# A change to a kernel

A Trainium2 kernel in Tile for eight cores. Each change is traced through the code before it is run; then its result is given, and at the end why.

## The inputs

From the reference program:

~~~python
D_MODEL = 1024
BATCH = 1
SEQ = 256
DEPTH = 2
CTX_LEN = 256
GRID_W = 64
D_MIX = D_MODEL
RET_DIM = D_MIX // 2
DIFF_DIM = D_MIX - RET_DIM
RET_HEADS = 4
RET_HEAD_DIM = RET_DIM // RET_HEADS
DIFF_HEADS = 4
DIFF_V_HEAD = DIFF_DIM // DIFF_HEADS
DIFF_QK_HEAD = DIFF_V_HEAD // 2
D_PROJ = 4 * RET_DIM + 3 * DIFF_DIM
PROJ_SPLITS = [RET_DIM, 2 * RET_DIM, 3 * RET_DIM, 4 * RET_DIM, 4 * RET_DIM + DIFF_DIM, 4 * RET_DIM + 2 * DIFF_DIM]
CHUNK = 128
Q_BLOCK = 128
D_FF = 2816
N_EXPERTS = 8
TOP_K = 2
N_DENSE = (DEPTH + 1) // 2
N_MOE = DEPTH // 2
ROPE_BASE = 10000.0
EPS = 1e-6
kernel_name = "hymba_retnet_diffattn_moe_prefix_block"
~~~

The reference program's inputs, by name, type and shape, before any split over the cores:

~~~text
x: bfloat16 [1, 256, 1024]
c: bfloat16 [1, 1024]
ctx: bfloat16 [1, 256, 1024]
c_ctx: bfloat16 [1024]
ada_w: bfloat16 [2, 1024, 6144]
ada_b: bfloat16 [2, 6144]
norm1_g: bfloat16 [2, 1024]
norm2_g: bfloat16 [2, 1024]
w_in: bfloat16 [2, 1024, 3584]
ret_decay_fwd: bfloat16 [2, 4]
ret_decay_bwd: bfloat16 [2, 4]
ret_gn_g: bfloat16 [2, 512]
diff_qn_g: bfloat16 [2, 64]
diff_kn_g: bfloat16 [2, 64]
lam_q1: bfloat16 [2, 64]
lam_k1: bfloat16 [2, 64]
lam_q2: bfloat16 [2, 64]
lam_k2: bfloat16 [2, 64]
diff_subln_g: bfloat16 [2, 128]
w_out: bfloat16 [2, 1024, 1024]
ffn_w_gate: bfloat16 [1, 1024, 2816]
ffn_w_up: bfloat16 [1, 1024, 2816]
ffn_w_down: bfloat16 [1, 2816, 1024]
router_w: bfloat16 [1, 1024, 8]
router_b: bfloat16 [1, 8]
moe_w_gate: bfloat16 [1, 8, 1024, 2816]
moe_w_up: bfloat16 [1, 8, 1024, 2816]
moe_w_down: bfloat16 [1, 8, 2816, 1024]
~~~

## The kernel

This version passes the check below. Parts that the changes do not touch are left out, as marked.

~~~python
import math
import ml_dtypes
import numpy as np
import concourse.bass as bass
import concourse.tile as tile
from concourse import mybir
BF = mybir.dt.bfloat16
F16 = mybir.dt.float16
F32 = mybir.dt.float32
I32 = mybir.dt.int32
AF = mybir.ActivationFunctionType
OP = mybir.AluOpType
AX = mybir.AxisListType
GROUPS = [list(range(8))]
EPS = 1e-6
C0 = 128
CX = 64
FB = ((0, 128), (128, 128), (256, 96))
NFE = 22
def input_shard_spec():
    c8 = ("core_a", "core_b", "hbm")
    c4 = ("core_a", "core_b")
    return {
        "ada_w": (None, None, c8),
        "ada_b": (None, c8),
        "ret_decay_fwd": (None, c4),
        "ret_decay_bwd": (None, c4),
        "ret_gn_g": (None, c4),
        "ffn_w_gate": (None, None, c8),
        "ffn_w_up": (None, None, c8),
        "ffn_w_down": (None, c8, None),
        "moe_w_gate": (None, c8, None, None),
        "moe_w_up": (None, c8, None, None),
        "moe_w_down": (None, c8, None, None),
    }
def _tables():
    p = np.arange(128)
    t_key = np.stack([128 * ((p >> 4) & 1) + 16 * (4 * b + (p >> 5)) + (p & 15) for b in range(2)], 1)
    t_sig = t_key.T.reshape(-1)
    inv = 10000.0 ** (-np.arange(16) / 16.0)
    def rope(t):
        ang = np.concatenate([(t // 64)[:, None] * inv, (t % 64)[:, None] * inv], 1)
        ang = np.concatenate([ang] * 4, 1).T
        return np.cos(ang), np.sin(ang)
    rt = np.zeros((128, 128))
    for m in range(128):
        if m % 64 < 32:
            rt[m + 32, m] = -1.0
        else:
            rt[m - 32, m] = 1.0
    j = np.broadcast_to(np.arange(256.0), (128, 256))
    f32c = np.concatenate([rt, j, *rope(t_sig), *rope(np.arange(256))], 1).astype(np.float32)
    percore = np.zeros((8, 128, 784), np.float32)
    for r in range(8):
        s = r % 2
        cq, sq = rope(128 * s + np.arange(128))
        percore[r, :, 2 + r] = 1.0
        percore[r, :, 16:144] = cq
        percore[r, :, 144:272] = sq
        for l, tk in enumerate((p[:, None] + 128 * np.arange(2), t_key)):
            percore[r, :, 272 + 256 * l : 528 + 256 * l] = (128 * s + p[None, None, :] - tk[:, :, None]).reshape(128, 256)
    blk = np.zeros((128, 128))
    blk[:64, :64] = blk[64:, 64:] = 1 / 64
    tri = (p[:, None] < p[None, :]).astype(float)
    f16c = np.concatenate([np.eye(128), blk, tri, np.ones((128, 128))], 1).astype(np.float16)
    return f32c, percore, f16c, np.eye(128).astype(ml_dtypes.bfloat16)
def kernel(tc: tile.TileContext, ins: dict, outs: list) -> None:
    nc = tc.nc
    ve, sc, gp, te, sy = nc.vector, nc.scalar, nc.gpsimd, nc.tensor, nc.sync
    tb_f32, tb_core, tb_f16, tb_bf = _tables()
    d_f32 = nc.inline_tensor(tb_f32, name="tab_f32")
    d_core = nc.inline_tensor(tb_core, name="tab_core")
    d_f16 = nc.inline_tensor(tb_f16, name="tab_f16")
    d_bf = nc.inline_tensor(tb_bf, name="tab_bf")
    pid = nc.partition_id([mybir.EngineType.SP, mybir.EngineType.DVE, mybir.EngineType.PE])
    head = pid // 2
    half = pid % 2
    from contextlib import ExitStack
    with ExitStack() as st:
        cst = st.enter_context(tc.sbuf_pool(name="cst", bufs=1))
        act = st.enter_context(tc.sbuf_pool(name="act", bufs=1))
        wk = st.enter_context(tc.sbuf_pool(name="wk", bufs=1))
        ps = st.enter_context(tc.psum_pool(name="ps", bufs=8))
        big = st.enter_context(tc.sbuf_pool(name="big", bufs=1))
        class Region:
            def __init__(self, lo, hi):
                self.lo, self.hi, self.at = lo, hi, lo
            def tile(self, shape, dt, name):
                n = math.prod(shape[1:]) * mybir.dt.size(dt)
                n = -(-n // 32) * 32
                assert self.at + n <= self.hi, (name, self.at, n, self.hi)
                t = big.tile(list(shape), dt, name=name, offset=self.at)
                self.at += n
                return t
        RB = 45056
        r_wg, r_wu, r_wd = (lambda: Region(0, RB)), (lambda: Region(RB, 2 * RB)), (lambda: Region(2 * RB, 3 * RB))
        S_LO, S_MID, S_HI = 3 * RB, 3 * RB + 27648, 3 * RB + 27648 + 14336
        reg_g, reg_u, reg_d = r_wg(), r_wu(), r_wd()
        s_hi0 = Region(S_MID, S_HI)
        def psum(name, dt=F32):
            return ps.tile([128, 2048 // mybir.dt.size(dt)], dt, name=name, tag="ps")
        def warm(n, behind, N=128):
            w = psum("warm")
            for i in range(n):
                m = te.matmul(w[:, :N], identb[:], identb[:, :N], start=True, stop=True)
                tc.add_manual_dep(m.ins, behind.ins.name, NOSYNC, reason="warm")
                behind = m
        def bc(ap, shape):
            return ap.to_broadcast(shape)
        epsc = cst.tile([128, 1], F32, name="epsc")
        ve.memset(epsc[:], EPS)
        LNEXP, SILU = "natural_log_exp_and_others", "silu_and_others"
        loaded, users = [None], []
        NOSYNC = mybir.DependencyInfo(mybir.DependencyClass.NoSync, mybir.DependencyReason.DATA)
        def table(name):
            t = sc.preload_act_table_set(name)
            for u in users:
                tc.add_manual_dep(t.ins, u, NOSYNC, reason="table")
            users.clear()
            loaded[0] = t.ins.name
        def actv(*a, **k):
            i = sc.activation(*a, **k)
            tc.add_manual_dep(i.ins, loaded[0], NOSYNC, reason="table")
            users.append(i.ins.name)
            return i
        table(LNEXP)
        def rsqrt(out, in_, scale=1.0):
            actv(out, in_, AF.Ln, bias=epsc[: out.shape[0]], scale=scale)
            return actv(out, out, AF.Exp, scale=-0.5)
        def silu_exp(out, x, t, behind=None):
            i = actv(t, x, AF.Exp, scale=-1.0)
            if behind is not None:
                tc.add_manual_dep(i.ins, behind.ins.name, NOSYNC, reason="late")
            gp.tensor_scalar(t, t, 1e30, None, OP.min)
            actv(t, t, AF.Ln, bias=1.0)
            actv(t, t, AF.Exp, scale=-1.0)
            ve.tensor_tensor(out, t, x, OP.mult)
        SYNC = mybir.DependencyInfo(mybir.DependencyClass.Sync, mybir.DependencyReason.DATA)
        loads = {}
        def after(anchor, *starts):
            loads.setdefault(anchor, []).extend(starts)
        def reached(anchor, inst):
            for s in loads.pop(anchor, []):
                tc.add_manual_dep(s().ins, inst.ins.name, SYNC, reason=anchor)
        ada0 = reg_u.tile([128, 8, 768], BF, "ada0")
        xn = reg_u.tile([128, 8, 512], F32, "xn")
        u_mark = reg_u.at
        xrow = reg_u.tile([128, 4, 1024], BF, "xrow")
        identb = cst.tile([128, 128], BF, name="identb")
        for xc, n in ((0, "x"), (1, "ctx")):
# ... lines 151 to 153 left out
        sel12 = cst.tile([128, 24], BF, name="sel12")
        rowa = cst.tile([28, 128], BF, name="rowa")
        rowb = cst.tile([32, 128], BF, name="rowb")
        rowc = cst.tile([8, 128], BF, name="rowc")
# ... lines 158 to 160 left out
        adaw = [ada0, reg_g.tile([128, 8, 768], BF, "ada1")]
        def load_ada(l, k):
            return sy.dma_start(
                out=adaw[l][:, k : k + 2, :],
                in_=ins["ada_w"][l, 128 * k : 128 * k + 256, :].rearrange("(k p) f -> p k f", p=128),
            )
# ... lines 167 to 169 left out
        for l in range(2):
            reg = (reg_g, reg_d)[l]
            win.append(reg.tile([128, 8, 7, 128], BF, f"win{l}"))
            wout.append(reg.tile([128, 8, 1024], BF, f"wout{l}"))
        def load_win(l, k):
            v = ins["w_in"][l].rearrange("(k p) (g h c) -> h k p g c", p=128, g=7, h=4)
            return sy.dma_start(out=win[l][:, k], in_=v[bass.ds(head, 1), k].rearrange("o p g c -> (o p) g c"))
        def load_win_part(k, g):
            v = ins["w_in"][0].rearrange("(k p) (g h c) -> h g p k c", p=128, g=7, h=4)
            src = v[bass.ds(head, 1), g, :, k : k + 4].rearrange("o p k c -> (o p) k c")
            return sy.dma_start(out=win[0][:, k : k + 4, g], in_=src)
        for i, n in ((0, "norm1_g"), (16, "norm2_g")):
            sy.dma_start(out=rowb[i : i + 16, :], in_=ins[n][:, :].rearrange("l (k p) -> (l k) p", p=128))
        for g in (5, 4, 1, 0):
            load_win_part(0, g)
        dec = cst.tile([128, 4], BF, name="dec")
        pcc = cst.tile([128, 784], F32, name="pcc")
        f32c = cst.tile([128, 896], F32, name="f32c")
        f32n = s_hi0.tile([128, 512], F32, "f32n")
        f16c = cst.tile([128, 512], F16, name="f16c")
        ident, blk64, tri, ones16 = (f16c[:, 128 * i : 128 * i + 128] for i in range(4))
        rtmp = Region(S_LO, S_MID)
        lamv = cst.tile([128, 4, 2, 64], BF, name="lamv")
        def load_decay(i, n):
            return sy.dma_start(out=dec[:, i : i + 2], in_=ins[n][:, :].rearrange("l o -> (l o)").partition_broadcast(128))
        def load_row(i, n, c, w):
            return sy.dma_start(out=rowc[i : i + 2, c : c + w], in_=ins[n][:, :])
        def load_lam(i, n):
            return sy.dma_start(out=lamv[:, i, :, :], in_=ins[n][:, :].partition_broadcast(128))
# ... lines 199 to 217 left out
        rbt = cst.tile([128, 8], BF, name="rbt")
        rwt = cst.tile([128, 8, 8], BF, name="rwt")
        def load_wout(l, k):
            return sy.dma_start(
                out=wout[l][:, k : k + 2],
                in_=ins["w_out"][l, 128 * k : 128 * k + 256, :].rearrange("(k p) f -> p k f", p=128),
            )
        d_mark = reg_d.at
        wfg = reg_d.tile([128, 8, 352], BF, "wfg")
        wfu = reg_d.tile([128, 8, 352], BF, "wfu")
        wfd = s_hi0.tile([128, 3, 1024], BF, "wfd")
        def load_ffn(dst, n, k):
            return sy.dma_start(out=dst[:, k : k + 4], in_=ins[n][0, 128 * k : 128 * k + 512, :].rearrange("(k p) f -> p k f", p=128))
        def load_wfd(i):
            f0, fn = FB[i]
            return sy.dma_start(out=wfd[:fn, i, :], in_=ins["ffn_w_down"][0, f0 : f0 + fn, :])
        def load_router():
            sy.dma_start(out=rbt[:], in_=ins["router_b"][0, :].partition_broadcast(128))
            return sy.dma_start(out=rwt[:], in_=ins["router_w"][0].rearrange("(k p) e -> p k e", p=128))
        ru, rg_, rd = r_wu(), r_wg(), r_wd()
        NP = NFE // 2
        wu, wg, wd = [None] * NP, [None] * NP, [None] * NP
        def load_gu(dst, reg, n, f):
            dst[f] = reg.tile([128, 8, 256], BF, f"{n}{f}")
            return sy.dma_start(out=dst[f][:], in_=ins[n][0, 0, :, 256 * f : 256 * f + 256].rearrange("(k p) f -> p k f", p=128))
        def load_wd(f):
            wd[f] = rd.tile([128, 2, 1024], BF, f"wd{f}")
            return sy.dma_start(out=wd[f][:], in_=ins["moe_w_down"][0, 0, 256 * f : 256 * f + 256, :].rearrange("(f p) d -> p f d", p=128))
# ... lines 246 to 266 left out
        def gather(src, shape, dt, name, reg=None):
            sh = [shape[0], 8] + list(shape[1:])
            dst = reg.tile(sh, dt, name) if reg else act.tile(sh, dt, name=name)
            with tc.collective(replica_groups=GROUPS, shared_outs=[dst[:]], sems=1) as cc:
                cc.remote_dma_broadcast_einops(dst[:], src[:], remote_sem=cc.sems[0], repeat="R p f -> S p R f")
                cc.wait_inc(cc.sems[0], 16, acquire=[dst[:]])
            return dst
        def gather_h(srcs, nx, name, regs, pieces):
            dst = [reg.tile([128, 8 * nx, 8, 32], F16, f"{name}{n}") for n, reg in enumerate(regs)]
            flat = []
            for d, src, n in zip(dst, srcs, pieces):
                m = 8 * nx // n
                flat += [(d[:, m * i : m * i + m], src.rearrange("p (a j) -> p a j", j=32)[:, m * i : m * i + m]) for i in range(n)]
            with tc.collective(replica_groups=GROUPS, shared_outs=[d[:] for d in dst], sems=len(flat)) as cc:
                for i, (d, src) in enumerate(flat):
                    cc.remote_dma_broadcast_einops(d, src, remote_sem=cc.sems[i], repeat="R p a j -> S p a R j")
                for i, (d, _) in enumerate(flat):
                    cc.wait_inc(cc.sems[i], 16, acquire=[d])
            return [lambda k, d=d: d[:, nx * k : nx * k + nx].rearrange("p x S j -> p (x S j)") for d in dst]
        def gather_t(src, name, reg):
            dst = reg.tile([128, 8, 8, 32], F16, name)
            sv = src.rearrange("p (a j) -> p a j", j=32)
            with tc.collective(replica_groups=GROUPS, shared_outs=[dst[:]], sems=2) as cc:
                for i in range(2):
                    cc.remote_dma_broadcast_einops(
                        dst[:, 4 * i : 4 * i + 4], sv[:, 4 * i : 4 * i + 4], remote_sem=cc.sems[i], repeat="R p a j -> S p a R j"
                    )
                for i in range(2):
                    cc.wait_inc(cc.sems[i], 16, acquire=[dst[:, 4 * i : 4 * i + 4]])
            return dst[:].rearrange("p k S j -> p k (S j)")
        def alltoall(src, F, name, reg=None, dst=None):
            dst = dst or (reg.tile([128, 8, F], F16, name) if reg else act.tile([128, 8, F], F16, name=name))
            with tc.collective(replica_groups=GROUPS, shared_outs=[dst[:]], sems=1) as cc:
                cc.remote_dma_broadcast_einops(dst[:], src[:], remote_sem=cc.sems[0], rearrange="R p S f -> S p R f")
                cc.wait_inc(cc.sems[0], 16, acquire=[dst[:]])
            return dst
        def ada(l, behind=None):
            mp = psum(f"mp{l}")
            for k in range(8):
                for i in range(6):
                    m = te.matmul(mp[:, 2 * i : 2 * i + 2], adaw[l][:, k, 128 * i : 128 * i + 128], silc[:, k, :], start=(k == i == 0), stop=False)
                    if k == i == 0 and behind:
                        tc.add_manual_dep(m.ins, behind, NOSYNC, reason="late")
            mine = cst.tile([128, 12], F32, name=f"modmine{l}")
            te.matmul(mp[:, 0:12], rowa[:12, :], sel12[:12, 12 * l : 12 * l + 12], start=False, stop=True)
            i = sc.copy(mine[:], mp[:, 0:12])
            reached(f"mod{l}", i)
            return mine
        def ada_gather(l, mine):
            full = gather(mine, [128, 12], F32, f"mod{l}")
            modt[l] = full[:].rearrange("p r (i v) -> p (r i) v", v=2)
        def mod(l, j):
            return modt[l][:, 8 * j : 8 * j + 8, :]
        ab = {}
        def make_ab(l):
            for n, (g, js, jc) in enumerate(((g1[l], 0, 1), (g2[l], 3, 4))):
                a = cst.tile([128, 8, 2], F32, name=f"A{l}{n}")
                i = ve.scalar_tensor_tensor(a[:], mod(l, jc), 1.0, bc(g.unsqueeze(2), [128, 8, 2]), OP.add, OP.mult)
                if n == 0:
                    ab[l, "inst"] = i
                ab[l, n] = (a, mod(l, js))
        order = {}
        def pin(inst):
            e = inst.ins.engine
            if e in order:
                tc.add_manual_dep(inst.ins, order[e], NOSYNC, reason="order")
            order[e] = inst.ins.name
            return inst
        onesb = cst.tile([128, 128], BF, name="onesb")
        ve.memset(onesb[:], 1.0 / 1024)
        one1 = rtmp.tile([128, 128], F32, "one1")
        gp.memset(one1[:], 1.0)
        identf = cst.tile([128, 128], F32, name="identf")
# ... lines 340 to 343 left out
        xsq = rtmp.tile([128, 4], F32, "xsq")
        xr_ = rtmp.tile([128, 4], F32, "xr_")
        dg = rtmp.tile([128, 4, 128], F32, "dg")
        rstx = rtmp.tile([128, 512], F32, "rstx")
        junks = [rtmp.tile([128, 1024], BF, f"junkx{b}") for b in range(2)]
# ... lines 349 to 351 left out
        cola = cst.tile([128, 28], F32, name="cola")
        th = cst.tile([128, 16], F32, name="th")
        silc = cst.tile([128, 8, 2], F16, name="silc")
        def squares(x):
            b = 2 * x
            pin(actv(junks[0][:], xrow[:, b], AF.Square, accum_out=xsq[:, b : b + 1]))
            pin(ve.scalar_tensor_tensor(junks[1][:], xrow[:, b + 1], 1.0, xrow[:, b + 1], OP.mult, OP.mult, accum_out=xsq[:, b + 1 : b + 2]))
        def transposes(x):
            for i in range(2):
                for k in range(4):
                    for b in range(2):
                        pin(te.transpose(
                            xps[x][i][:, 256 * k + 128 * b : 256 * k + 128 * b + 128],
                            xrow[:, 2 * x + b, 128 * (4 * i + k) : 128 * (4 * i + k) + 128],
                            identb[:],
                        ))
        def factors(x):
            bs = slice(2 * x, 2 * x + 2)
            pin(actv(xr_[:, bs], xsq[:, bs], AF.Ln, bias=epsc[:], scale=1.0 / 1024))
            pin(actv(xr_[:, bs], xr_[:, bs], AF.Exp, scale=-0.5))
        def diagonals(x):
            for b in range(2):
                pin(ve.tensor_scalar(dg[:, 2 * x + b], identf[:], xr_[:, 2 * x + b : 2 * x + b + 1], None, OP.mult))
        def spread_factors(x):
            for b in range(2):
                pin(te.matmul(rxp[x][:, 128 * b : 128 * b + 128], one1[:], dg[:, 2 * x + b], start=True, stop=True))
            pin(sc.copy(rstx[:, 256 * x : 256 * x + 256], rxp[x][:, 0:256]))
        def normed(x, i):
            v = xps[x][i][:].rearrange("p (k f) -> p k f", k=4)
            xs = slice(256 * x, 256 * x + 256)
            pin(ve.tensor_tensor(xn[:, 4 * i : 4 * i + 4, xs], v, bc(rstx[:, xs].unsqueeze(1), [128, 4, 256]), OP.mult))
# ... lines 383 to 405 left out
        spread_factors(1)
        mine0 = ada(0, order[mybir.EngineType.PE])
        normed(1, 0)
        normed(1, 1)
        ada_gather(0, mine0)
        xres = act.tile([128, 8, 2, 32], F32, name="xres")
        tpb = psum("tpb", BF)
        warm(30, te.transpose(tpb[:, 0:32], rowb[:], identb[:32, :32]))
        cols = cst.tile([128, 32], F32, name="cols")
        sc.copy(cols[:], tpb[:, 0:32])
        g1 = [cols[:, 8 * l : 8 * l + 8] for l in range(2)]
        g2 = [cols[:, 16 + 8 * l : 24 + 8 * l] for l in range(2)]
        make_ab(0)
        behind = ab[0, "inst"].ins.name
        def late(inst):
            tc.add_manual_dep(inst.ins, behind, NOSYNC, reason="late")
        reg_u.at = u_mark
        h0 = reg_u.tile([128, 8, 512], F16, "h0")
        h0lo = reg_u.tile([128, 8, 512], F16, "h0lo")
        A, B = ab[0, 0]
        h32 = [rtmp.tile([128, 512], F32, f"h32{i}") for i in range(3)]
        def hi_part(k, x):
            xs = slice(256 * x, 256 * x + 256)
            if k % 2 and x:
                pin(ve.tensor_scalar(h0[:, k, xs], xn[:, k, xs], A[:, k, x : x + 1], B[:, k, x : x + 1], OP.mult, OP.add))
            else:
                pin(actv(h0[:, k, xs], xn[:, k, xs], AF.Identity, scale=A[:, k, x : x + 1], bias=B[:, k, x : x + 1]))
        def lo_part(k):
            t = h32[k % 3]
            for x in range(2):
                xs = slice(256 * x, 256 * x + 256)
                pin(ve.tensor_scalar(t[:, xs], xn[:, k, xs], A[:, k, x : x + 1], B[:, k, x : x + 1], OP.mult, OP.add))
            i = gp.tensor_tensor(h0lo[:, k], t[:], h0[:, k], OP.subtract) if k % 2 else pin(ve.tensor_tensor(h0lo[:, k], t[:], h0[:, k], OP.subtract))
            return i.ins.name
        done_lo = 0
# ... lines 441 to 449 left out
        def pool_late(inst):
            tc.add_manual_dep(inst.ins, pool_free, NOSYNC, reason="late")
# ... lines 452 to 458 left out
        lnt = cst.tile([128, 4], F32, name="lnt")
        lg = cst.tile([128, 4], F32, name="lg")
        absd = cst.tile([128, 4], F32, name="absd")
# ... lines 462 to 464 left out
        mn = cst.tile([128, 4], F32, name="mn")
# ... lines 466 to 468 left out
        lgb = cst.tile([128, 4], F32, name="lgb")
        ve.tensor_scalar(lgb[:], lg[:], 256.0, lnks, OP.mult, OP.add)
        nlg = cst.tile([128, 4], F32, name="nlg")
        ve.tensor_scalar(nlg[:], lg[:], -1.0, None, OP.mult)
        kscol = cst.tile([128, 1], F32, name="kscol")
        ve.memset(kscol[:], lnks)
        dtab = [cst.tile([128, 4, 128], F32, name=f"D{l}") for l in range(2)]
        def make_dtab(l, behind):
            D = dtab[l]
# ... lines 478 to 486 left out
            for i in acts:
                tc.add_manual_dep(i.ins, behind, NOSYNC, reason="late")
# ... lines 489 to 492 left out
        nlam = [cst.tile([128, 1], F32, name=f"nlam{l}") for l in range(2)]
        lam_i = [0.8 - 0.6 * float(np.exp(-0.3 * l)) for l in range(2)]
        def make_lam(pin):
            lp = cst.tile([128, 4, 64], F32, name="lp")
            pin(ve.tensor_tensor(lp[:, 0:2], lamv[:, 0], lamv[:, 1], OP.mult))
            pin(ve.tensor_tensor(lp[:, 2:4], lamv[:, 2], lamv[:, 3], OP.mult))
            ls = cst.tile([128, 4], F32, name="ls")
            pin(ve.tensor_reduce(ls[:], lp[:], AX.X, OP.add))
            pin(actv(ls[:], ls[:], AF.Exp))
            for l in range(2):
                ve.scalar_tensor_tensor(nlam[l][:], ls[:, 2 + l : 3 + l], -lam_i[l], ls[:, l : l + 1], OP.add, OP.subtract)
        sclc = cst.tile([128, 8], F32, name="sclc")
        marks = {}
        def make_ropes(behind):
            tpc = psum("tpc", BF)
            i = te.transpose(tpc[:, 0:8], rowc[:], identb[:8, :8])
            marks["tpc"] = i.ins.name
            tc.add_manual_dep(i.ins, behind.ins.name, NOSYNC, reason="late")
            colc = cst.tile([128, 8], F32, name="colc")
            late(ve.tensor_copy(colc[:], tpc[:, 0:8]))
            late(ve.tensor_copy(sclc[:, 0:2], colc[:, 0:2]))
            for l in range(2):
                late(ve.tensor_scalar(sclc[:, 2 + l : 3 + l], colc[:, 2 + l : 3 + l], 1.0 - lam_i[l], None, OP.mult))
            late(ve.tensor_scalar(sclc[:, 4:6], colc[:, 4:6], 0.125, None, OP.mult))
            late(ve.tensor_copy(sclc[:, 6:8], colc[:, 6:8]))
        dtmp = [s_hi0.tile([128, 2, 128], F32, f"dtmp{i}") for i in range(5)]
        make_dtab(0, behind)
        def mixer(l, hk, hlok, hkb, hq, hloq):
            nx = 2 if l == 0 else 1
            nq = 128 * nx
            W = win[l]
            reg = Region(S_LO, S_MID)
            cosk, sink = rope_k[l]
            def mw(shape, dt, name):
                return reg.tile(shape, dt, name + str(l))
# ... lines 528 to 534 left out
            qf = mw([128, 128], F32, "qf")
            room = Region(RB, RB + 28672) if l == 0 else Region(S_LO, reg.at)
            rsk = [mw([128, 512], F32, f"rsk{c}") for c in range(2)]
            rsq = mw([128, 4], F32, "rsq")
            def lw(shape, dt, name):
                return room.tile(shape, dt, name + str(l))
# ... lines 541 to 549 left out
            rq16 = mw([128, 256], F16, "rq16")
            sc.copy(rk16[:], rkp[:])
            sc.copy(rq16[:, :nq], rqp[:, :nq])
            gth = mw([128, 256], F32, "gth")
            sg = mw([128, 256], F32, "sg")
# ... lines 555 to 557 left out
            for k in range(8):
                i = te.matmul(dkp[:], W[:, k, 5], hlok(k), start=False, stop=(k == 7))
                if k == 4 and l == 0:
                    tc.add_manual_dep(i.ins, marks["tpc"], NOSYNC, reason="late")
                te.matmul(dqp[:, :nq], W[:, k, 4], hloq(k), start=False, stop=(k == 7))
            gps = psum("gps")
            for k in range(8):
                i = te.matmul(gps[:, :nq], W[:, k, 3], hq(k), start=(k == 0), stop=(k == 7))
            order = {mybir.EngineType.PE: i.ins.name}
            def pin(inst):
                e = inst.ins.engine
                if e in order:
                    tc.add_manual_dep(inst.ins, order[e], NOSYNC, reason="order")
                order[e] = inst.ins.name
                return inst
            def mm(*a, **k):
                return pin(te.matmul(*a, **k))
            def act_(*a, **k):
                return pin(actv(*a, **k))
            def rsqrt_(out, in_, scale=1.0):
                act_(out, in_, AF.Ln, bias=epsc[:], scale=scale)
                return act_(out, out, AF.Exp, scale=-0.5)
            def keep(n):
                w = psum("warm")
                for _ in range(n):
                    mm(w[:, 0:128], identb[:], identb[:], start=True, stop=True)
# ... lines 584 to 587 left out
            def v_block(b):
                vps[b] = psum("vp")
                for k in range(8):
                    mm(vps[b][:, 0:256], hkb(k, b), W[:, k, 2:7:4, :], start=(k == 0), stop=(k == 7))
            def v_copy(b):
                act_(vr[:, b], vps[b][:, 0:128], AF.Identity, accum_out=vs[:, b : b + 1])
                pin(sc.copy(v16[:, b, 128:256], vps[b][:, 128:256]))
            def v_center(b, n):
                bs = slice(b, b + n)
                pin(ve.scalar_tensor_tensor(v16[:, bs, 0:128], bc(vs[:, bs].unsqueeze(2), [128, n, 128]), -1.0 / 128, vr[:, bs], OP.mult, OP.add))
# ... lines 598 to 632 left out
            act_(rsk[0][:], msk[0][:], AF.Ln, bias=epsc[:], scale=1.0 / 64)
            khi_done = pin(sc.copy(khi[:, 0:256], kf[:]))
            pin(sc.copy(qhi[:, 0:128], qf[:]))
            act_(rsk[0][:], rsk[0][:], AF.Exp, scale=-0.5)
            v_block(1)
# ... lines 638 to 645 left out
            send = act.tile([128, 8, 32 * nx], F16, name=f"mixs{l}")
# ... lines 647 to 650 left out
            nks = [128 * nb for nb in nbs]
            p16 = [(lw if l == 0 else mw)([128, 2, 512], F16, f"p16{x}") for x in xs]
            s32 = [[(lw if l == 0 else mw)([128, nks[x]], F32, f"s32{x}{c}") for c in range(2)] for x in xs]
            stat = mw([128, 16], F32, "stat")
            sums, mx, nmx, rc = (stat[:, 4 * i : 4 * i + 4] for i in range(4))
            sp = {}
            def scores(x):
                q = slice(128 * x, 128 * x + 128)
                sp[x] = [psum("sp"), psum("sp")]
                for qa, ka in ((qhi, khi), (qlo, khi), (qhi, klo)):
                    for c in range(2):
                        pp = slice(64 * c, 64 * c + 64)
                        mm(sp[x][c][:, : nks[x]], qa[pp, q], ka[pp, kks[x]], start=(qa is qhi and ka is khi), stop=(ka is klo))
            def softmax(x):
                for c in range(2):
                    j = 2 * x + c
                    col = lambda t: t[:, j : j + 1]
                    pin(ve.tensor_tensor_reduce(s32[x][c][:], sp[x][c][:, : nks[x]], rsk[c][:, kks[x]], 1.0, -3.0e38, OP.mult, OP.max, col(mx)))
                    pin(ve.tensor_scalar(col(nmx), col(mx), -1.0, col(rsq), OP.mult, OP.mult))
                    act_(p16[x][:, c, : nks[x]], s32[x][c][:], AF.Exp, scale=col(rsq), bias=col(nmx), accum_out=col(sums))
            dg = [[lw([128, 128], F16, f"dg{x}{c}") for c in range(2)] for x in xs]
            def shares(x):
                for c in range(2):
                    j = 2 * x + c
                    pin(ve.reciprocal(rc[:, j : j + 1], sums[:, j : j + 1]))
                    if c:
                        pin(ve.tensor_scalar(dg[x][c][:], ident, rc[:, j : j + 1], nlam[l][:], OP.mult, OP.mult))
                    else:
                        pin(ve.tensor_scalar(dg[x][c][:], ident, rc[:, j : j + 1], None, OP.mult))
            rs, sd, at, ob = {}, {}, {}, {}
            def ret_scores(x):
                rs[x] = psum("rs")
                for b in range(nbs[x]):
                    t = 128 * (k0s[x] + b)
                    mm(rs[x][:, 128 * b : 128 * b + 128], rk16[:, t : t + 128], rq16[:, 128 * x : 128 * x + 128], start=True, stop=True)
            def decays(x):
                nb = nbs[x]
                sd[x] = lw([128, nb, 128], F16, f"sd{x}")
                pin(ve.tensor_tensor(sd[x][:], rs[x][:, : nks[x]].rearrange("p (b q) -> p b q", q=128), dtab[l][:, 0:nb], OP.mult))
            def weights(x):
                at[x] = lw([128, nks[x]], F16, f"atb{x}")
                banks = [psum("at") for _ in range(nbs[x] // 2)]
                for c in range(2):
                    for b in range(nbs[x]):
                        mm(
                            banks[b // 2][:, 128 * (b % 2) : 128 * (b % 2) + 128],
                            p16[x][:, c, 128 * b : 128 * b + 128],
                            dg[x][c][:],
                            start=(c == b % 2 == 0),
                            stop=(c == b % 2 == 1),
                        )
                for i, p in enumerate(banks):
                    pin((sc.copy if i else ve.tensor_copy)(at[x][:, 256 * i : 256 * i + 256], p[:, 0:256]))
            def attended(t, x):
                if t not in ob:
                    ob[t] = psum(f"ob{t}")
                nb = nbs[x]
                for b in range(nb):
                    w = at[x][:, 128 * b : 128 * b + 128] if t else sd[x][:, b]
                    mm(ob[t][:, 128 * x : 128 * x + 128], v16[:, k0s[x] + b, 128 * t : 128 * t + 128], w, start=(b == 0), stop=(b == nb - 1))
            zt, rt_, ss = {}, {}, {}
            def out_z(t):
                zt[t] = lw([128, nq], F32, f"z{t}")
                if t:
                    pin(ve.tensor_scalar(zt[t][:], ob[t][:, :nq], sclc[:, 2 + l : 3 + l], None, OP.mult))
                else:
                    pin(ve.scalar_tensor_tensor(zt[t][:], ob[t][:, :nq], sclc[:, l : l + 1], sg[:, :nq], OP.mult, OP.mult))
            def out_sq(t):
                s2 = lw([128, nq], BF, f"s2{t}")
                act_(s2[:], ob[t][:, :nq], AF.Square)
                ss[t] = psum("oss")
                mm(ss[t][:, :nq], onesb[:], s2[:], start=True, stop=True)
            def out_send(t):
                split = lambda ap: ap.rearrange("p (x S i) -> p x S i", x=nx, S=8)
                i = pin(ve.tensor_tensor(sv[:, t], split(zt[t][:]), split(rt_[t][:]), OP.mult))
                if t:
                    reached(f"mix{l}", i)
# ... lines 728 to 737 left out
            v_block(3)
            keep(24 if nx == 2 else 16)
            v_copy(2)
            v_copy(3)
# ... lines 742 to 761 left out
            out_sq(1)
            keep(30 if nx == 2 else 24)
            pin(ve.tensor_tensor(sg[:, :nq], gth[:, :nq], gps[:, :nq], OP.mult))
            out_z(0)
# ... lines 766 to 788 left out
            def update(ks):
                o = ops[ks.start // 4][:, 0 : 4 * nt].rearrange("p (k x j) -> p k x j", k=4, x=nx)
                tmp = wk.tile([128, 4, nx, 32], F32, name=f"tmpo{l}")
                ve.tensor_tensor(tmp[:], o, bc(mod(l, 2)[:, ks, 0:nx].unsqueeze(3), [128, 4, nx, 32]), OP.mult)
                xr = xres[:, ks, 0:nx]
                return ve.tensor_tensor(xr, xr, tmp[:], OP.add)
            return update, done
        def norm_own(l, n, nx, update, lo=False):
            A, B = ab[l, n]
            T = 32 * nx
            sq = wk.tile([128, 8, 64], BF, name="sqo")
            h = wk.tile([128, 8, 2, 32], F32, name="hown")
            r = wk.tile([128, 64], F32, name="rown")
            o = wk.tile([128, 512], F16, name="own16")[:, : 8 * T]
            o2 = wk.tile([128, 512], F16, name="own16lo")[:, : 8 * T]
# ... lines 804 to 807 left out
            def pin(inst):
                nonlocal last
                if last is not None:
                    tc.add_manual_dep(inst.ins, last, NOSYNC, reason="order")
                last = inst.ins.name
                return inst
# ... lines 814 to 821 left out
            ov, o2v = (t.rearrange("p (k x i) -> p k x i", k=8, x=nx) for t in (o, o2))
            m = 2 if nx == 2 else 4
            for k in range(0, 8, m):
                ks = slice(k, k + m)
# ... lines 826 to 831 left out
                for ks in halves:
                    Bb = bc(B[:, ks, 0:nx].unsqueeze(3), [128, 4, nx, 32])
                    pin(ve.tensor_tensor(h[:, ks, 0:nx], h[:, ks, 0:nx], Bb, OP.add))
                    pin(ve.tensor_tensor(o2v[:, ks], h[:, ks, 0:nx], ov[:, ks], OP.subtract))
            return o, o2, i
        def xq(src):
            return lambda k: src[:, k].rearrange("p (x t) -> p x t", x=2)[:, :, bass.ds(half * 128, 128)]
        update, done = mixer(0, lambda k: h0[:, k], lambda k: h0lo[:, k], lambda k, b: h0[:, k, 128 * b : 128 * b + 128], xq(h0), xq(h0lo))
        mine1 = ada(1, done.ins.name)
        h2, _, done = norm_own(0, 1, 2, update)
        warm(30, done)
        table(SILU)
        reg = Region(S_LO, S_MID)
        (h2a,) = gather_h([h2], 2, "h2all", [reg], (4,))
        ada_gather(1, mine1)
        a16 = reg.tile([128, 3, 512], F16, "affn")
        slf0 = None
        for f, (f0, fn) in enumerate(FB):
            gpm, upm = psum("gpm"), psum("upm")
            for k in range(8):
                for w, pt in ((wfg, gpm), (wfu, upm)):
                    i = te.matmul(pt[:fn, :], w[:, k, f0 : f0 + fn], h2a(k), start=(k == 0), stop=(k == 7))
                    if f == k == 0 and w is wfg:
                        reached("h2", i)
            sl = reg.tile([128, 512], F16, f"slf{f}") if f < 2 else slf0
            slf0 = sl if f == 0 else slf0
            actv(sl[:fn], gpm[:fn, :], AF.Silu)
            ve.tensor_tensor(a16[:fn, f], sl[:fn], upm[:fn, :], OP.mult)
        rreg = Region(S_LO, S_MID)
        yr = [rreg.tile([128, 8, 256], F16, f"yrecv{c}") for c in range(2)]
        with tc.collective(replica_groups=GROUPS, shared_outs=[t[:] for t in yr], sems=2) as cc:
            for c in range(2):
                ys = reg.tile([128, 8, 256], F16, f"ysend{c}")
                for d in range(4):
                    D = 4 * c + d
                    yp = psum("yp")
                    for f, (f0, fn) in enumerate(FB):
                        i = te.matmul(yp[:], wfd[:fn, f, 128 * D : 128 * D + 128], a16[:fn, f], start=(f == 0), stop=(f == 2))
                    for x in range(2):
                        dst = ys[:, :, 64 * d + 32 * x : 64 * d + 32 * x + 32]
                        src = yp[:, 256 * x : 256 * x + 256].rearrange("p (S j) -> p S j", S=8)
                        gate = mod(0, 5)[:, D, x : x + 1]
                        if x:
                            last = ve.tensor_scalar(dst, src, gate, None, OP.mult)
                        else:
                            actv(dst, src, AF.Identity, scale=gate)
                reached(f"y{c}", last)
                cc.remote_dma_broadcast_einops(yr[c][:], ys[:], remote_sem=cc.sems[c], rearrange="R p S f -> S p R f")
                cc.wait_inc(cc.sems[c], 16, acquire=[yr[c][:]])
        table(LNEXP)
        make_ab(1)
        warm(40, i)
        yps = [psum("ysum0"), psum("ysum1")]
        def update(ks):
            c = ks.start // 4
            for r in range(8):
                te.matmul(yps[c][:, 0:256], ident, yr[c][:, r], start=(r == 0), stop=(r == 7))
            xr = xres[:, ks]
            return ve.tensor_tensor(xr, xr, yps[c][:, 0:256].rearrange("p (k x i) -> p k x i", k=4, x=2), OP.add)
        h1, h1lo, done = norm_own(1, 0, 2, update, lo=True)
        warm(40, done)
        s_hi1 = Region(S_MID, S_HI)
        reg_d.at = d_mark
        h1a, h1l = gather_h([h1, h1lo], 2, "h1all", [reg_d, s_hi1], (4, 2))
        def sq_(src):
            return lambda k: src(k)[:, 0:256].rearrange("p (S j) -> p S j", S=8)[:, :, bass.ds(half * 16, 16)]
        update, done = mixer(1, h1a, h1l, lambda k, b: h1a(k)[:, 128 * b : 128 * b + 128], sq_(h1a), sq_(h1l))
        h3, _, done = norm_own(1, 1, 1, update)
        h3_done = done
        warm(30, done)
        table(SILU)
        reg = Region(S_LO, S_MID)
        h3a = gather_t(h3, "h3all", reg)
        lgp = psum("lgp")
        lt = act.tile([128, 2, 8], F32, name="lt")
        for b in range(2):
            for k in range(8):
                i = te.matmul(lgp[:, 8 * b : 8 * b + 8], h3a[:, k, 128 * b : 128 * b + 128], rwt[:, k, :], start=(k == 0), stop=(k == 7))
        htok = reg.tile([128, 2, 1024], F16, "htok")
        for b in range(2):
            for c in range(2):
                hp = psum("hp", F16)
                for k in range(4):
                    te.transpose(hp[:, 128 * k : 128 * k + 128], h3a[:, 4 * c + k, 128 * b : 128 * b + 128], ident)
                sc.copy(htok[:, b, 512 * c : 512 * c + 512], hp[:, 0:512])
        ve.tensor_tensor(lt[:], lgp[:, 0:16].rearrange("p (b e) -> p b e", b=2), bc(rbt[:].unsqueeze(1), [128, 2, 8]), OP.add)
        mx8 = act.tile([128, 2, 8], F32, name="mx8")
        for b in range(2):
            ve.max(mx8[:, b], lt[:, b])
        v1, v2 = mx8[:, :, 0], mx8[:, :, 1]
        le = lt[:, :, bass.ds(pid, 1)].rearrange("p b o -> p (b o)")
        sel16 = act.tile([128, 2], F16, name="sel16")
        ve.tensor_tensor(sel16[:], le, v2, OP.is_ge)
        pop = psum("pop")
        te.matmul(pop[:, 0:1], tri, sel16[:, 0:1], start=True, stop=True)
        te.matmul(pop[:, 1:2], tri, sel16[:, 1:2], start=True, stop=False)
        te.matmul(pop[:, 1:2], ones16, sel16[:, 0:1], start=False, stop=True)
        te.matmul(pop[:, 2:3], ones16, sel16[:, 0:1], start=True, stop=False)
        te.matmul(pop[:, 2:3], ones16, sel16[:, 1:2], start=False, stop=True)
        pos = act.tile([128, 3], F32, name="pos")
        ve.tensor_copy(pos[:], pop[:, 0:3])
        cnt = act.tile([128, 1], I32, name="cnt")
        ve.tensor_copy(cnt[:], pos[:, 2:3])
        sel = act.tile([128, 2], F32, name="sel")
        ve.tensor_copy(sel[:], sel16[:])
        ed = act.tile([128, 2], F32, name="ed")
        gate = act.tile([128, 2], F32, name="gate")
        ve.tensor_tensor(ed[:], v1, v2, OP.add)
        ve.scalar_tensor_tensor(ed[:], ed[:], -0.5, le, OP.mult, OP.add)
        actv(ed[:], ed[:], AF.Tanh)
        ve.tensor_scalar(ed[:], ed[:], 0.5, 0.5, OP.mult, OP.add)
        ve.tensor_tensor(gate[:], ed[:], sel[:], OP.mult)
        zs = [reg.tile([128, 8, 128], F16, f"zsend{c}") for c in range(2)]
        n = C0
        oreg = Region(S_MID, S_HI)
        zr = [oreg.tile([128, 8, 128], F16, f"zrecv{c}") for c in range(2)]
        P, Pg = (reg.tile([128, 2, n], F16, nm) for nm in ("P", "Pg"))
        sla, slb = (reg.tile([128, n], F32, nm) for nm in ("sla", "slb"))
        ae = reg.tile([128, NFE, n], F16, "ae")
        y16 = reg.tile([128, 1024], F16, "ye")
        hs = reg.tile([128, 8, n], F16, "hs")
        pgt = reg.tile([128, 256], F16, "pgt")
        zacc = oreg.tile([128, 8, 256], F16, "zacc")
        aex = oreg.tile([128, NFE, CX], F16, "aex")
        hsx = oreg.tile([128, 8, CX], F16, "hsx")
        yxt = reg.tile([128, 8, CX], F16, "yxt")
        yx = reg.tile([CX, 1024], F16, "yx")
        pgx = oreg.tile([CX, 256], F16, "pgx")
        posx = act.tile([128, 2], F32, name="posx")
        i = gp.memset(zacc[:], 0.0)
        tc.add_manual_dep(i.ins, h3_done.ins.name, NOSYNC, reason="late")
        def one_hot(dst, n, at, weight):
            for b in range(2):
                ve.tensor_scalar(dst[:, b, :n], jrow[:, 0:n], at[:, b : b + 1], weight[:, b : b + 1], OP.is_equal, OP.mult)
        def rows_in(dst, n, at):
            one_hot(P, n, at, sel)
            m = 512 // n
            for k4 in range(0, 8, m):
                hsp = psum("hsp")
                for k in range(k4, k4 + m):
                    for b in range(2):
                        te.matmul(hsp[:, n * (k - k4) : n * (k - k4) + n], htok[:, b, 128 * k : 128 * k + 128], P[:, b, :n], start=(b == 0), stop=(b == 1))
                (ve.tensor_copy if k4 else sc.copy)(dst[:, k4 : k4 + m], hsp[:].rearrange("p (k n) -> p k n", k=m))
        def gate_up(dst, src, n):
            for f in range(NFE):
                eg, eu = psum("eg"), psum("eu")
                for w, pt in ((wg, eg), (wu, eu)):
                    for k in range(8):
                        te.matmul(pt[:, :n], w[f // 2][:, k, 128 * (f % 2) : 128 * (f % 2) + 128], src[:, k], start=(k == 0), stop=(k == 7))
                s_ = (sla, slb)[f % 2]
                actv(s_[:, :n], eg[:, :n], AF.Silu)
                ve.tensor_tensor(dst[:, f], s_[:, :n], eu[:, :n], OP.mult)
        def gates(dst, n, at):
            one_hot(Pg, n, at, gate)
            ptp = psum("ptp", F16)
            for b in range(2):
                te.transpose(ptp[:n, 128 * b : 128 * b + 128], Pg[:, b, :n], ident)
            ve.tensor_copy(dst[:n], ptp[:n, 0:256])
        def down_half(c, yp, fs):
            for f in fs:
                i = te.matmul(yp[:n], ae[:, f], wd[f // 2][:, f % 2, 512 * c : 512 * c + 512], start=(f == 0), stop=(f == NFE - 1))
            return i
        def down_copy(c, yp):
            ve.tensor_copy(y16[:n, 512 * c : 512 * c + 256], yp[:n, 0:256])
            sc.copy(y16[:n, 512 * c + 256 : 512 * c + 512], yp[:n, 256:512])
        def extra_rows():
            rows_in(hsx, CX, posx)
            gate_up(aex, hsx, CX)
            gates(pgx, CX, posx)
            ve.tensor_scalar(posx[:], posx[:], float(-CX), None, OP.add)
            yp = psum("yxp")
            for d in range(8):
                for f in range(NFE):
                    te.matmul(yp[:, CX * d : CX * d + CX], wd[f // 2][:, f % 2, 128 * d : 128 * d + 128], aex[:, f], start=(f == 0), stop=(f == NFE - 1))
            sc.copy(yxt[:], yp[:].rearrange("p (d n) -> p d n", d=8))
            yt = psum("yxt", F16)
            for d in range(8):
                te.transpose(yt[:CX, 128 * d : 128 * d + 128], yxt[:, d], ident)
            ve.tensor_copy(yx[:], yt[:CX, :])
            for d in range(0, 8, 2):
                zp = psum("zxp")
                for e in range(2):
                    te.matmul(zp[:, 256 * e : 256 * e + 256], yx[:, 128 * (d + e) : 128 * (d + e) + 128], pgx[:], start=True, stop=True)
                ve.tensor_tensor(zacc[:, d : d + 2], zacc[:, d : d + 2], zp[:].rearrange("p (d t) -> p d t", d=2), OP.add)
        rows_in(hs, n, pos)
        ve.tensor_scalar(posx[:], pos[:, 0:2], float(-C0), None, OP.add)
        gate_up(ae, hs, n)
        gates(pgt, n, pos)
        yp = [psum("yep0"), psum("yep1")]
        down_half(0, yp[0], range(NFE))
        engines = [mybir.EngineType.PE, mybir.EngineType.Activation, mybir.EngineType.DVE, mybir.EngineType.Pool, mybir.EngineType.SP]
        nrows = nc.values_load(cnt[0:1, 0:1], engines=engines, min_val=0, max_val=256)
        with tc.If(nrows > C0):
            with tc.For_i(C0, nrows, CX):
                extra_rows()
        NF0 = 3
        reg = r_wg()
        x4 = reg.tile([128, 8, 32], BF, "x4")
        orow = [reg.tile([32, 512], BF, f"orow{c}") for c in range(2)]
        oall = [reg.tile([32, 8, 512], BF, f"oall{c}") for c in range(2)]
        ov = outs[0][0].rearrange("(s S i) d -> s i S d", s=2, S=8)
        def finish(c):
            ks = slice(4 * c, 4 * c + 4)
            sp = psum("zsum")
            for r in range(8):
                te.matmul(sp[:, 0:128], ident, zr[c][:, r], start=(r == 0), stop=(r == 7))
            ve.tensor_tensor(x4[:, ks], sp[:, 0:128].rearrange("p (k i) -> p k i", i=32), xres[:, ks, 0, :], OP.add)
            tp = psum("tpo", BF)
            for k in range(4):
                te.transpose(tp[:32, 128 * k : 128 * k + 128], x4[:, 4 * c + k, :], identb[:])
            (ve.tensor_copy if c else sc.copy)(orow[c][:], tp[:32, 0:512])
        def store(c):
            for s in range(2):
                sy.dma_start(out=ov[s][:, :, 512 * c : 512 * c + 512], in_=oall[c][16 * s : 16 * s + 16])
        with tc.collective(replica_groups=GROUPS, shared_outs=[t[:] for t in (*zr, *oall)], sems=4) as cc:
            def send(c):
                cc.remote_dma_broadcast_einops(zr[c][:], zs[c][:], remote_sem=cc.sems[c], rearrange="R p S f -> S p R f")
            def spread(c):
                cc.remote_dma_broadcast_einops(oall[c][:], orow[c][:], remote_sem=cc.sems[2 + c], repeat="R p f -> S p R f")
            def wait(i):
                cc.wait_inc(cc.sems[i], 16, acquire=[(*zr, *oall)[i][:]])
            for c in range(2):
                if c:
                    down_half(1, yp[1], range(NF0, NFE))
                down_copy(c, yp[c])
                zps = [psum("zp") for _ in range(4)]
                for d, zp in enumerate(zps):
                    m = te.matmul(zp[:, 0:256], ident, zacc[:, 4 * c + d], start=True, stop=False)
                if c == 0:
                    m = down_half(1, yp[1], range(NF0))
                for d, zp in enumerate(zps):
                    D = 4 * c + d
                    i = te.matmul(zp[:, 0:256], y16[:n, 128 * D : 128 * D + 128], pgt[:n], start=False, stop=True)
                    tc.add_manual_dep(i.ins, m.ins.name, NOSYNC, reason="order")
                    dst = zs[c][:, :, 32 * d : 32 * d + 32]
                    src = zp[:, 0:256].rearrange("p (S t) -> p S t", S=8)
                    g5 = mod(1, 5)[:, D, 0:1]
                    if d % 2:
                        ve.tensor_scalar(dst, src, g5, None, OP.mult)
                    else:
                        actv(dst, src, AF.Identity, scale=g5)
                send(c)
                if c == 0:
                    wait(0)
            finish(0)
            spread(0)
            wait(1)
            finish(1)
            spread(1)
            wait(2)
            wait(3)
        for c in range(2):
            store(c)
~~~

## The check

Each version is built for the chip and then run in the instruction-level simulator with its race detector on. The run must end, and the outputs must be finite and agree with the reference within bounds. A version can fail by a data race, a semaphore race, a deadlock, NaN or inf, wrong values, a read of memory that it has not written, or a refusal by the build. The simulator fills memory that was never written with NaN and refuses most reads of bytes that still belong to an earlier tile. Tile gives a tile its slot at its first write; tiles of one tag take their slots in the order in which the code first writes them, while other ready work may be reordered; a deadlock over slots is found when the kernel is built.

## Change 1, to the kernel above

~~~diff
--- before.py
+++ after.py
@@ -13,7 +13,7 @@
 AX = mybir.AxisListType
 GROUPS = [list(range(8))]
 EPS = 1e-6
-C0 = 128
+C0 = 64
 CX = 64
 FB = ((0, 128), (128, 128), (256, 96))
 NFE = 22
@@ -991,9 +991,12 @@
             for f in fs:
                 i = te.matmul(yp[:n], ae[:, f], wd[f // 2][:, f % 2, 512 * c : 512 * c + 512], start=(f == 0), stop=(f == NFE - 1))
             return i
-        def down_copy(c, yp):
-            ve.tensor_copy(y16[:n, 512 * c : 512 * c + 256], yp[:n, 0:256])
-            sc.copy(y16[:n, 512 * c + 256 : 512 * c + 512], yp[:n, 256:512])
+        def down_copy(c, yp, behind):
+            for i in (
+                ve.tensor_copy(y16[:n, 512 * c : 512 * c + 256], yp[:n, 0:256]),
+                sc.copy(y16[:n, 512 * c + 256 : 512 * c + 512], yp[:n, 256:512]),
+            ):
+                tc.add_manual_dep(i.ins, behind.ins.name, NOSYNC, reason="order")
         def extra_rows():
             rows_in(hsx, CX, posx)
             gate_up(aex, hsx, CX)
@@ -1053,10 +1056,10 @@
             for c in range(2):
                 if c:
                     down_half(1, yp[1], range(NF0, NFE))
-                down_copy(c, yp[c])
                 zps = [psum("zp") for _ in range(4)]
                 for d, zp in enumerate(zps):
                     m = te.matmul(zp[:, 0:256], ident, zacc[:, 4 * c + d], start=True, stop=False)
+                down_copy(c, yp[c], m)
                 if c == 0:
                     m = down_half(1, yp[1], range(NF0))
                 for d, zp in enumerate(zps):
~~~

### Trace

1. The hunks, in order.
- `C0 = 128` becomes 64. This resizes `P`, `Pg`, `sla`, `slb`, `ae`, `hs` (all through `n = C0`), moves the `posx` offset, the bound of `tc.If(nrows > C0)` and the start of `For_i(C0, nrows, CX)`, and narrows the row slices `[:n]` of `y16`, `yp`, `pgt`.
- `down_copy` takes `behind` and puts a NOSYNC edge on the DVE and ACT copies of `yp` into `y16`.
- `down_copy(c, yp[c])` before the four `zp` tiles is removed.
- `down_copy(c, yp[c], m)` comes after the four `zacc` matmuls. It touches PSUM tag `ps` and the yep0/yep1 banks.

2. Shapes in `rows_in(hs, 64, pos)`. `m = 512 // 64 = 8`, so `range(0, 8, 8)` makes one trip with k4 = 0. Columns run 0:64 for k = 0 up to 448:512 for k = 7, exactly one bank of 512 fp32. The copy is `sc.copy(dst[:, 0:8], ...)` with k=8, n=64, and `hs` is [128, 8, 64], so it matches. Does the `start=True` of group k = 1 damage group k = 0? The Trainium skill's PSUM page says the flag clears written bits over the bank and not data. Group 0 has had both its matmuls (b = 0 and 1) before group 1 begins, so its data stays.

3. Is a tile now too narrow for the extra path, which shares `P`, `Pg`, `sla`, `slb`? `extra_rows` uses `P[:, b, :n]` with n = CX = 64, and `P` is [128, 2, 64]. `sla[:, :64]` is the whole tile. Both fit exactly. Nothing reads column 64 or above.

4. `gate_up(ae, hs, 64)`: `eg[:, :64]`, and `dst[:, f]` is [128, 64] for f = 0, 10 and 21. `ae` has 22 slices of 64, all written by `ve.tensor_tensor(dst[:, f], ...)`. `down_half` uses `ae[:, f]` as a stationary operand of 128 rows and 64 columns, so the output is 64 partitions and goes to `yp[:n]`, 512 columns. This agrees.

5. Are partitions 64 to 127 of `y16` or `pgt` read unwritten? `gates` writes `dst[:64]` from `ptp[:64, 0:256]`. `down_copy` writes `y16[:64]`, columns 512c to 512c+511. The reader is `te.matmul(zp[:, 0:256], y16[:n, 128 * D : ...], pgt[:n], ...)` with n = 64. For c = 0, D is 0..3 and the columns are 0..511; for c = 1, they are 512..1023. Every byte read is written under that name. No NaN enters here.

6. The final accumulate now contracts 64 rows onto a bank first written by a 128-row `ident` matmul. Could the two be different row tiles running at once in one bank? Both start at partition 0, so the 64-row matmul occupies array rows that the 128-row one also holds. They are not disjoint row tiles, and the tensor-engine page says matmuls start and complete in program order. The dense FFN mixes 128 and 96 rows into `yp` likewise. Output covers 128 partitions in both, so the written bits set by the first matmul make the second add.

7. Which rows does the loop process? `pos` is the exclusive count, `posx = pos - 64`. The first part covers positions 0..63 through `one_hot` against `jrow[:, 0:64]`. With nrows = 70: 70 > 64, one trip at index 64, and positions 64..69 map to `posx` 0..5. With nrows = 200: trips at 64, 128, 192; `posx` falls by 64 at each, after `rows_in` and `gates` have read it. At the third trip, position 199 gives 199 - 192 = 7. With nrows = 64, no trip, and all positions 0..63 are served. Negative `posx` matches no column, and unselected tokens carry weight 0. No row is lost or doubled.

8. With 256 tokens and two experts each of eight, the average is 64 rows, so some core must now loop unless every count is exactly 64. Is the body right when it runs? `yxp` takes 8 x 64 = 512 columns. `yxt[:, d]` is [128, 64] and its transpose lands in `yt[:64, 128d:128d+128]`, 1024 fp16 = 2048 bytes. `zp` is `yx` (64 rows) against `pgx` [64, 256], two halves of 256 in a bank, and is added into `zacc[:, d:d+2]`. `zacc` is zeroed before by `gp.memset` and added later by `ident`. fp16 rounding of these terms is of the same kind as that of `y16`.

9. Cores now differ in trip count. Could a fast core write memory a slow one still uses? `zr` occupies the first 4096 bytes of `oreg`, apart from `zacc`, `aex`, `hsx`, `pgx`. `oall` lies over `wg`, read in the loop. A core's `spread(0)` comes after `finish(0)`, which reads `zr[0]` acquired by `wait(0)`; that wait needs all eight sends, and a core's send follows its loop through `zacc`. The overlay is closed by that chain and by `shared_outs`. No collective stands inside the loop.

10. PSUM slots. During the loop only yep0 is held; yep1 has no slot until its first write in `down_half(1, ..., range(NF0))`. The loop therefore has seven slots. At c = 0, yep0 stays live across four `zp` and then yep1: 1 + 4 + 1 = 6 of 8.

11. c = 1: yep1, four old `zp`, and four new ones would be nine with yep0 freed. Is there a cycle? The fourth new one needs an old `zp` released. Its readers are the c = 0 gate operations on DVE and ACT, which need `y16` from `down_copy(0)`. That copy is behind the c = 0 `m`, a `zacc` matmul whose slots are free. Nothing there waits on c = 1. `down_copy(1)` waits behind the c = 1 `m` only. No cycle.

12. Which `m` does the edge name? At both trips it is the last `zacc` matmul, since the reassignment to `down_half(1, ...)` follows the call. The edge has no semaphore, but none of the copy's data comes from that matmul. The real dependency, the last `down_half` write of `yp[c]`, is a tracked read, and `y16` to the final matmul is tracked too. At c = 1 `yp[1]` is finished by `range(NF0, NFE)` with `stop=True` at f = 21 before the copy.

13. Same bank, two readers: DVE takes `yp[:n, 0:256]` and ACT takes 256:512 of one bank. Neither copy orders the other by the new edge, but Tile serializes same-bank pairs of two engines within a tensor.

14. Space falls: `P`, `Pg`, `ae`, `hs`, `sla`, `slb` all shrink, and `oreg` is unchanged. `make_dtab` and `norm_own` are partly left out and untouched.

15. No fault is found. The riskiest new access is the extra-row loop now taken on some cores, closed by the `posx` offset `float(-C0)` paired with `For_i(C0, nrows, CX)` and the per-trip `float(-CX)`. The moved copy is the second, closed by six of eight slots in use. Forecast: the version should pass.

Verdict before the run: it passes the check (chance of passing: 86 in 100).

### Result

The version deadlocked.

~~~text
concourse.bass_interp.DeadlockException: Deadlock detected!
Tile oall0_3107 (needed by I-3109, InstRemoteDMABroadcastHostgenTriggerAnt from kernel.py::1049) is waiting for a slot of tag 'offset=2560 bytes=8192 bufs=1 align_bytes=32' of pool 'big' (bufs=1); live tiles on the bytes of that tag's free slots: moe_w_gate0_1181, moe_w_gate1_1183, moe_w_gate2_1362.
Tile oall1_3108 (needed by I-3109, InstRemoteDMABroadcastHostgenTriggerAnt from kernel.py::1049) is waiting for a slot of tag 'offset=10752 bytes=8192 bufs=1 align_bytes=32' of pool 'big' (bufs=1); live tiles on the bytes of that tag's free slots: moe_w_gate2_1362, moe_w_gate3_1366, moe_w_gate4_1370.
Tile hsp_2435 (needed by I-2420, BassTileConditionalBlock from kernel.py::1027) is waiting for a slot of tag 'ps' of pool 'ps' (bufs=8); only 1 of that tag's slots is held (by yep0_2382), but this control-flow block can't start until as many are free as its body uses.
If the tiles on a line above must be live at the same time, raise bufs= for their tag or give some of them another tag.
If tiles on the same bytes must be live at the same time, give one of them other bytes, for example with offset= or a larger ring window.
Core 0, ins I-3115, InstMatmult from kernel.py::1061 deadlocked waiting for instruction I-3091, InstTensorTensor from kernel.py::1018 to complete in instruction I-3115
Core 0, ins I-3115, InstMatmult from kernel.py::1061 deadlocked waiting for instruction I-3101, InstMatmult from kernel.py::1017 to start in instruction I-3115
Core 0, ins I-3116, InstMatmult from kernel.py::1061 deadlocked waiting for instruction I-3091, InstTensorTensor from kernel.py::1018 to complete in instruction I-3116
Core 0, ins I-3116, InstMatmult from kernel.py::1061 deadlocked waiting for instruction I-3115, InstMatmult from kernel.py::1061 to start in instruction I-3116
[cut]
~~~

## Trying a fix

The third Tile line names the cycle: the block at 1027, `tc.If(nrows > C0)`, wants as many `ps` slots free as its body uses, and `yep0_2382` holds one. As eight exist and one is held, the body must count all eight. Only `down_copy(0, ...)` frees `yep0`. The new edge puts its copies behind `m`, a matmul reading `zacc`, which the block writes (1018). So block waits for copy, copy for `m`, `m` for block. The `oall` lines follow from the stuck block; the message is cut. Step 10's seven slots do not suffice. Before the change the copies had no such edge and could run ahead of the block. One repair is to free `yep0` before the block; dropping the edge at c = 0 alone keeps `C0 = 64`, the moved call and the edge at c = 1.

~~~diff
--- before.py
+++ after.py
@@ -997,5 +997,6 @@
                 sc.copy(y16[:n, 512 * c + 256 : 512 * c + 512], yp[:n, 256:512]),
             ):
-                tc.add_manual_dep(i.ins, behind.ins.name, NOSYNC, reason="order")
+                if c:
+                    tc.add_manual_dep(i.ins, behind.ins.name, NOSYNC, reason="order")
         def extra_rows():
             rows_in(hsx, CX, posx)
~~~

At c = 0 the copies depend only on `down_half(0, ...)` and may be scheduled while the block waits, which leaves eight slots free. At c = 1 the block is past, and the old `zp` slots are freed by gate operations that need nothing from c = 1. The remaining risks are that the call still stands after the block in the code, and that the loop now runs on more cores, where a hidden fault could show. Both look small. Chance of passing: 87 in 100.

The patched version passed the check.

The run confirms that freeing `yep0` of the edge at c = 0 ends the deadlock, with `C0 = 64`, the moved call and the edge at c = 1 in place; the patched version was not run on a chip. The patch cures the fault for the check. It gives up the order that the change wanted at c = 0. It also relies on the scheduler to place those copies ahead of the block, since the call still stands after it.

## Why change 1 failed

The rule comes from the message: a control-flow block starts only when as many slots of the tag are free as its body uses. `extra_rows` writes 52 `ps` tiles per trip: 1 `hsp`, 22 pairs `eg`/`eu`, 1 `ptp`, 1 `yxp`, 1 `yxt`, 4 `zxp`. These tiles share the eight slots of the tag, so the block can ask for at most eight; that it is refused with only one held shows that it asks for all eight. Before the change, `down_copy(c, yp[c])` at c = 0 depended on `down_half(0, ...)` and on nothing in the block.

On a chip. The build stops while the instructions are being ordered, so no program exists and nothing reaches a chip.

The trace in hindsight. Step 10 went wrong: "During the loop only yep0 is held ... The loop therefore has seven slots." The count is right, but it was assumed that seven suffice; the body's own demand was never counted, though `psum("eg"), psum("eu")` inside `for f in range(NFE)` shows 44 of its tiles.

Step 11 then called the c = 0 `m` "a `zacc` matmul whose slots are free" and followed no data. Its operand `zacc` is written in `extra_rows`, as step 8 itself had said.

Step 12 set the edge aside because "none of the copy's data comes from that matmul". A NOSYNC edge still orders. Step 15 leaned on "six of eight slots", a count for the code after the loop.

Asking whether `yep0` could still be released before `tc.If(nrows > C0)` would have shown the change: yes before the diff, no after it, and yes again in the patched version.

To carry over. When an ordering edge or any other dependency is put on an instruction that must run before a pool slot is freed, follow its source through its own dependencies: if it depends on a control-flow block that draws on the same tag, a slot taken before the block is held across it. Then compare the slots left with how many slots the whole body uses.
